# A change to a kernel

A Trainium2 kernel in raw Bass. Each change is traced through the code before it is run; then its result is given, and at the end why.

## The inputs

From the reference program:

~~~python
D_MODEL = 2048
BATCH = 1
SEQ = 256
DEPTH = 2
HEAD_DIM = 128
A_HEADS = 6
A_HALF = HEAD_DIM // 2
A_WIDTH = A_HEADS * HEAD_DIM
B_HEADS = 6
B_WIDTH = B_HEADS * HEAD_DIM
B_Q_RANK = 512
B_KV_RANK = 256
IDX_HEADS = 16
IDX_DIM = 64
TOPK_MAX = 256
C_GROUPS = 4
C_GROUP_DIM = 128
C_WIDTH = C_GROUPS * C_GROUP_DIM
CHUNK = 128
MIX_WIDTH = A_WIDTH + B_WIDTH + C_WIDTH
IN_SIZES = (A_WIDTH, A_WIDTH, A_WIDTH, B_Q_RANK, B_KV_RANK, IDX_DIM, IDX_HEADS, C_WIDTH, C_WIDTH)
IN_COLS = sum(IN_SIZES)
MEM_LEN = 256
X_HEADS = 4
X_DIM = 128
FFN_HIDDEN = ((-(-8 * D_MODEL // 3) + 255) // 256) * 256
REL_BUCKETS = 32
REL_MAX_DIST = 128
REL_HEADS = A_HEADS + B_HEADS
Q_BLOCK = 128
EPS = 1e-6
DEPTH_2 = 1
HEAD_DIM_2 = 64
N_Q_HEADS = D_MODEL // 128
N_KV_HEADS = 4
Q_PER_KV = N_Q_HEADS // N_KV_HEADS
ATTN_W = N_Q_HEADS * HEAD_DIM_2
KV_W = N_KV_HEADS * HEAD_DIM_2
WINDOW = 128
BLOCK = 128
SSM_W = D_MODEL // 2
GROUP = 16
N_GROUPS = SSM_W // GROUP
STATE = 64
NORM_EPS = 1e-6
def setup_inputs(seed=0):
    out = dict(first_inputs(seed))
    for name, value in second_inputs(seed + 1).items():
        if name != "x":
            out[name + "_2"] = value
    return out
def setup_inputs(seed=0):
    import zlib
    import numpy as np
    out = dict(_drawn_inputs(seed))
    spreads = {}
    factors = {'c_ln_g': 2.932,
     'c_ln_b': 6.368,
     'norm_w_2': 8.0,
     'q_norm_w_2': 8.0,
     'k_norm_w_2': 8.0,
     'sinks_2': 8.0,
     'A_re_2': 64.0,
     'A_im_2': 64.0,
     'log_dt_2': 64.0,
     'B_re_2': 64.0,
     'B_im_2': 64.0,
     'C_re_2': 64.0,
     'C_im_2': 64.0,
     'b_glu_2': 53.093}
    for name, (base, spread) in spreads.items():
        noise = np.random.default_rng([zlib.crc32(name.encode()), seed]).standard_normal(out[name].shape)
        drawn = base * np.exp(spread * noise) if base else spread * noise
        out[name] = __import__('jax').numpy.asarray(drawn.astype(out[name].dtype))
    for name, factor in factors.items():
        out[name] = (out[name] * factor).astype(out[name].dtype)
    return out
~~~

## The kernel

This version passes the check below. Parts that the changes do not touch are left out, as marked.

~~~python
import math
from contextlib import ExitStack
import concourse.bass as bass
import numpy as np
from concourse import mybir
F32 = mybir.dt.float32
F32R = mybir.dt.float32r
ALU = mybir.AluOpType
ACT = mybir.ActivationFunctionType
AX = mybir.AxisListType
P = 128
D = 2048
KD = D // P
T = 256
NT = T // P
L = 2
# ... lines 17 to 19 left out
FF = 5632
# ... lines 21 to 23 left out
KU = 2
W = 512
SLOTS = 4
# ... lines 27 to 31 left out
        self.unit, self.index = unit, index
        self.packed = name in PACKED or form == "F"
        self.ku = KU * W // width if self.packed else KU
        self.units = kchunks // self.ku
        self.parity, self.turn = index % 2, index // 2
        self.end = unit + self.units
        self.blocks = width // P
def plan(specs):
    groups, unit = {}, 0
# ... lines 41 to 45 left out
NJ = FF // W
# ... lines 47 to 55 left out
START = [(f"mem_{a}{l}", KD, W, form) for l in range(L) for a, form in (("k", "C"), ("v", "T"))]
MG, MU = plan(START)
LAYER = [("cq", KD, W, "T"), ("ckv", KD, 336, "T"), ("qk0", KD, W, "C"), ("qi0", 4, W, "C"), ("uv1", 2, 256, "T"),
# ... lines 59 to 61 left out
LAYER = list(halves(LAYER, FOLDED))
# ... lines 63 to 70 left out
LG, LU = plan(LAYER)
# ... lines 72 to 90 left out
def woven(groups, steps):
    units = [("unit", g, n) for g in groups for n in range(g.units)]
    out, left = [], sorted(steps, key=lambda s: s[0])
    for n in range(len(units) + 1):
        while left and left[0][0] <= n:
            out.append(left.pop(0)[1:])
# ... lines 97 to 102 stand in the diff
    for name in MIXING:
        at += LG[name].units
        ends[name] = at
    early = ("ckv", "cub", "qk1a", "qk1b", "qi0", "uq1")
# ... lines 107 to 116 left out
    for tag, at, pitch, late in (("b", ends["uk1"] + 2, 2.7, (1, 2, 3, 4)),
                                 ("a", ends["va1"] - 2.4, 2, (1, 1.35, 2.35, 3.35))):
# ... lines 119 to 151 left out
LTP = numbered(LTURNS)
# ... lines 153 to 191 left out
STURNS = [f"norm{q}" for q in range(4)] + ["rsb0", "rsb1"] + [name for step in SMIX for name in turns_of(*step)]
STURNS += [f"mix{q}" for q in range(4)]
STP = numbered(STURNS + ([] if len(STURNS) % 2 == 0 else ["end"]))
# ... lines 195 to 201 stand in the diff
    eng.sem_inc(passed, 1)
class Pos:
    def __init__(self, layer, turn=None):
        self.layer, self.turn = layer, turn
    def n(self, kind, count):
        per, step, before = COUNTS[kind] if isinstance(kind, str) else (kind, 0, 0)
        if self.layer is None:
            return count
        value = self.layer * per + (before + count)
        return value if self.turn is None or not step else self.turn * step + value
# ... lines 212 to 230 left out
def build(nc, stream, x, mem, x_cols, mem_cols, params, rows, post_g, sparams, sinks, onehot, rel, b_rows, c_pack, out,
          toep_scratch, mem_scratch, turn_scratch, map_scratch, b_scratch, u_scratch):
    ctx = ExitStack()
    with ctx:
        place = [nc.sbuf_base + (-nc.sbuf_base) % 512]
        base = place[0]
        ctx.enter_context(nc.sbuf_tensor("arena", [P, (nc.sbuf_usable_end - base) // 4 - 16], F32))
        def at_offset(name, offset, shape, dt=F32):
            return nc.alloc_sbuf_tensor_at(name, shape, dt, offset=offset)
        def sb(name, shape, dt=F32):
            here = place[0]
# ... lines 242 to 248 stand in the diff
        x_at = place[0]
        xhl = sb("xhl", [P, KD, 2, T], F32R)
        xh, xl = xhl[:, :, 0, :], xhl[:, :, 1, :]
# ... lines 252 to 256 left out
        row_at = place[0]
# ... lines 258 to 274 left out
        qp_at = place[0]
# ... lines 276 to 278 left out
        r_at = place[0]
# ... lines 280 to 299 left out
        sg = at_offset("sg", r_at, [P, NT, W])
        hm = [at_offset(f"hm{n}", r_at + 4096 * (1 + n), [P, NT, W]) for n in range(2)]
        rsb = sb("rsb", [P, T])
        rs_wide = sb("rs_wide", [P, NT, P])
        made_at = r_at + 12288
# ... lines 305 to 309 left out
        ctmp = [at_offset(f"ctmp{n}", made_at + 4096 * n, [P, 4 * NCT, 32]) for n in range(2)]
        assert made_at + 24576 <= place[0] + 4096
        b_raw = at_offset("b_raw", made_at, [P, 8 * P])
# ... lines 313 to 320 stand in the diff
        memT = at_offset("memT", qp_at, [P, KD, T])
        xT = at_offset("xT", y_at, [P, KD, T])
        memkv = at_offset("memkv", r_at + 8192, [P, L, 2, 4 * T])
# ... lines 324 to 333 left out
        r_at = qp_at + 16384
# ... lines 335 to 364 left out
        acc = [ctx.enter_context(nc.psum_tensor(f"acc{n}", [P, NT, W], F32)) for n in range(2)]
        tp = [ctx.enter_context(nc.psum_tensor(f"tp{n}", [P, 4, T], F32)) for n in range(2)]
        accC = [a[:, :, :].rearrange("p a (b t) -> p (a b) t", t=T) for a in acc]
        def sem(name):
            return ctx.enter_context(nc.semaphore(name))
        raw_loaded = [sem(f"raw_loaded{s}") for s in range(SLOTS)]
        hi_done = sem("hi_done")
        split_done = sem("split_done")
# ... lines 373 to 380 left out
        unit_used = sem("unit_used")
        acc_read = [sem(f"acc_read{n}") for n in range(2)]
# ... lines 383 to 416 left out
        x_hi = sem("x_hi")
# ... lines 418 to 448 left out
        dots_used = sem("dots_used")
        score_masked = sem("score_masked")
# ... lines 451 to 456 stand in the diff
        window_ready = sem("window_ready")
        ssm_ready = sem("ssm_ready")
# ... lines 459 to 480 left out
        whole = sem("whole")
# ... lines 482 to 497 left out
        ss, rs = small[:, 0:2], small[:, 2:4]
# ... lines 499 to 529 left out
        def take_turn(pe, pos, turn):
            pe.wait_ge(tp_read[turn % 2], pos.n("turn2", turn // 2 + 1))
            return tp[turn % 2]
        def see_turn(eng, pos, turn):
            eng.wait_ge(tp_full, pos.n("turn", turn + 1))
            return tp[turn % 2]
        def after_turn(eng, pos, turn):
            eng.wait_ge(tp_read[turn % 2], pos.n("turn2", turn // 2 + 2))
# ... lines 538 to 543 stand in the diff
        def after_group(eng, pos, g):
            eng.wait_ge(acc_read[g.parity], pos.n("acc", g.turn + 2))
        passed = sem("passed")
# ... lines 547 to 574 left out
        def _(sp):
# ... lines 576 to 579 left out
            for s in range(SLOTS):
                sp.wait_ge(split_done, s + 1)
                sp.dma_start(flat(raw[s]), stream[s * P:(s + 1) * P, :]).then_inc(raw_loaded[s], 16)
                load_mem(s + 1, max(2, 4 * s), 4 * s + 4)
            with sp.Fori(1, (MU + L * LU + SU) // SLOTS) as i:
                for s in range(SLOTS):
                    sp.wait_ge(split_done, i * SLOTS + (s + 1))
                    sp.dma_start(flat(raw[s]), stream[bass.ds((i * SLOTS + s) * P, P), :]).then_inc(raw_loaded[s], 16)
# ... lines 588 to 599 left out
        def _(pe):
            def product(pos, g, a_h, a_l, only=None, quad_ready=None, unit_ready=None, also_read=None,
                        chunk_ready=None, begin=0):
                a = (acc if g.form == "T" else accC)[g.parity]
                for n in range(begin, g.units) if only is None else (only,):
# ... lines 605 to 614 left out
                    for k in range(g.ku):
# ... lines 616 to 618 left out
                        first, final = c == 0, c == g.kchunks - 1
                        high, low = part_of(hi[s], g, k), part_of(lo[s], g, k)
                        if g.form == "T":
                            for t in range(NT):
                                o = a[:, t, 0:g.width]
                                ah, al = a_h[:, c, t * P:(t + 1) * P], a_l[:, c, t * P:(t + 1) * P]
# ... lines 625 to 660 left out
            def last_product(pos, g, a_h, a_l, also_read=None):
                early = g.units - 2
                for n in range(early):
                    product(pos, g, a_h, a_l, only=n, also_read=also_read)
                a = acc[g.parity]
                for t in range(NT):
                    for n in range(early, g.units):
                        if n == 0 and t == 0:
                            pe.wait_ge(acc_read[g.parity], pos.n("acc", g.turn + 1))
                            if also_read is not None:
                                also_read()
                        s = (g.unit + n) % SLOTS
                        if t == 0:
                            pe.wait_ge(split_done, pos.n("unit", g.unit + n + 1 + SLOTS))
                        for k in range(KU):
                            c = n * KU + k
                            ah, al = a_h[:, c, t * P:(t + 1) * P], a_l[:, c, t * P:(t + 1) * P]
                            nc.tensor.matmul(a[:, t, :], ah, hi[s][:, k, :], start=c == 0, stop=False)
                            nc.tensor.matmul(a[:, t, :], ah, lo[s][:, k, :], start=False, stop=False)
                            last = nc.tensor.matmul(a[:, t, :], al, hi[s][:, k, :], start=False,
                                                    stop=c == g.kchunks - 1)
                        if t == NT - 1:
                            last.then_inc(unit_used, 1)
                    if t == 0:
                        last.then_inc(first_tile, 1)
# ... lines 686 to 714 left out
            def transposes(pos, turn, blocks, begins=True, ends=True):
                o = take_turn(pe, pos, turn) if begins else tp[turn % 2]
                for c, t, src in blocks:
                    last = nc.tensor.transpose(o[:, c, t * P:(t + 1) * P], src, ident[:, :])
                if ends:
                    last.then_inc(tp_full, 1)
# ... lines 721 to 742 left out
                by_tile = g.form == "T"
# ... lines 744 to 878 left out
            for layer in range(L):
# ... lines 880 to 995 left out
                branch_products(pos, 0, "wo", xh, xl, lambda q: pe.wait_ge(mix_split, pos.n(4, q + 1)))
                ready = raw_start(pos, 1, "xpre", LTP, LG["xq"])
                xq, xo = LG["xq"], LG["xo0"]
# ... lines 999 to 1050 left out
                for i in range(NT):
                    x_out(1, i)
                branch_products(pos, 1, "xo", cqh, cql)
# ... lines 1054 to 1067 stand in the diff
                    product(pos, LG[f"up{j}"], xh, xl)
# ... lines 1069 to 1083 stand in the diff
            product(pos, SG["q1"], xh, xl)
            pe.wait_ge(rs_spread, pos.n(1, 1))
            for t in range(NT):
# ... lines 1087 to 1177 left out
        class Splitter:
# ... lines 1179 to 1181 left out
            def ahead(self, pos, g, limit=LU + SLOTS):
                while self.next < min(g.end + self.LEAD, limit):
                    self.split(pos, self.next)
                    self.next += 1
            def before(self, pos, g, n, limit):
                while self.next < min(g.unit + n + 1 + self.LEAD, limit):
                    self.split(pos, self.next)
                    self.next += 1
            def new_layer(self):
                self.next -= LU
# ... lines 1192 to 1202 stand in the diff
                a = see_group(act, pos, g)
                a = a[:, 0:g.blocks, :] if g.form == "C" else a[:, :, 0:g.width]
                nc.scalar.activation(out, a, func).then_inc(acc_read[g.parity], 1)
            def scaled_group(pos, g, out, func=ACT.Copy):
# ... lines 1207 to 1210 left out
                last.then_inc(acc_read[g.parity], 1)
# ... lines 1212 to 1222 left out
            def across_high(pos, tag, turns, gain, g):
                for q in range(4):
# ... lines 1225 to 1229 left out
                    last.then_inc(x_hi, 1)
# ... lines 1231 to 1238 left out
            def raw_norm(pos, k, tag, turns, gain, g):
# ... lines 1240 to 1257 left out
                else:
                    units.before(pos, g, -1, g.end)
                    act.wait_ge(tp_early, pos.n(6, 2 * k))
                    for c in range(4):
                        if c == 2:
                            see_turn(act, pos, turns[f"{tag}0"])
                        nc.scalar.activation(xh[:, c, :], o[:, c, :], ACT.Copy, scale=gain(c)).then_inc(tile_high, 2)
# ... lines 1265 to 1419 left out
            for layer in range(L):
# ... lines 1421 to 1429 left out
                for step, *at in MIX:
# ... lines 1431 to 1481 left out
                    elif step == "ix":
# ... lines 1483 to 1488 left out
                        nc.scalar.activation(lg[n % 2][:, :, 0:P * (i + 1)], o[:, :, 0:P * (i + 1)], ACT.Relu,
                                             scale=float(64 ** -0.5)).then_inc(tp_read[LTP[f"ix{i}_{b}"] % 2], 1)
# ... lines 1491 to 1520 left out
                    elif step == "mix":
# ... lines 1522 to 1528 left out
                        act.wait_ge(unit_used, pos.n("unit", LG["cub"].unit + s + 1 + SLOTS))
# ... lines 1530 to 1553 left out
                def x_high(m, i):
                    act.wait_ge(x_values, pos.n(4, 2 * m + i + 1))
                    part = values_of(i)[:, 2 * m:2 * m + 2, :]
                    nc.scalar.activation(cqh[:, 2 * m:2 * m + 2, i * P:(i + 1) * P], part, ACT.Copy).then_inc(x_hi, 1)
# ... lines 1558 to 1576 left out
                def gate(pos, j):
                    g = LG[f"gate{j}"]
                    units.ahead(pos, g)
                    a = see_group(act, pos, g)
                    if j:
                        act.wait_ge(gated, pos.n("gated", j))
                    else:
                        act.wait_ge(in_roots, pos.n("norm", 3 * NT))
                    for t in range(NT):
                        last = nc.scalar.activation(sg[:, t, :], a[:, t, :], ACT.Silu, scale=rs[:, t:t + 1])
# ... lines 1587 to 1593 stand in the diff
                    units.ahead(pos, LG[f"up{j}"])
                    downs(pos, j - 1)
                def downs(pos, j):
                    if j == NJ - 2:
                        units.ahead(pos, LG[f"down{j}_2"])
                        if layer == L - 1:
                            act.wait_ge(turns_stored[1], 16 * (NCT // 2))
# ... lines 1601 to 1614 stand in the diff
                        c = j - 2
                        makes = 0 <= c < NCT
                        if j == NJ - 1:
# ... lines 1618 to 1620 left out
                        if makes:
                            if c == 0:
                                act.wait_ge(maps_made, 1)
                            for half in range(2):
                                units.before(pos, LG[f"gate{j}"], 2 * half, LU + SLOTS)
                                act.drain()
                                for b in range(2 * half, 2 * half + 2):
                                    n = 4 * c + b
                                    nc.scalar.activation(turn_a[:, b, :], iota[:, :], ACT.Copy, scale=ssm[:, 3, n:n + 1])
                                    last = nc.scalar.activation(turn_b[:, b, :], iota[:, :], ACT.Identity,
                                                                scale=ssm[:, 5, n:n + 1], bias=round_)
                            last.then_inc(whole, 1)
                        gate(pos, j)
                        across(pos, j - 1)
                        if makes:
# ... lines 1636 to 1648 left out
                            nc.scalar.activation(cos_, cos_, ACT.Identity, scale=-1.0, bias=one_).then_inc(turned, 1)
# ... lines 1650 to 1673 left out
            def ahead(name):
                units.ahead(pos, SG[name], SU)
# ... lines 1676 to 1710 left out
            for step, *at in SMIX:
# ... lines 1712 to 1789 left out
                elif step == "b_spread":
# ... lines 1791 to 1793 left out
                    for q in range(2):
                        at_ = SC["halves"].start + q
                        last = nc.scalar.activation(wide[:, :, 64 * q:64 * q + 64], b_part[:, :, :], ACT.Copy,
                                                    scale=spar[0:96, at_:at_ + 1])
# ... lines 1798 to 1822 left out
            for n in range(2):
# ... lines 1824 to 1831 left out
                last.then_inc(acc_read[g.parity], 1)
# ... lines 1833 to 1842 left out
            mix_high(3)
            ahead("out3")
# ... lines 1845 to 1855 stand in the diff
                    dve.wait_ge(in_roots, pos.n("norm", NT * k + t + 1))
                    nc.vector.tensor_scalar(y[:, t, :], src[:, t, :], rs[:, t:t + 1], None, ALU.mult)\
                      .then_inc(in_rows, 1)
                units.before(pos, g, -1, g.end)
                for q in range(4):
                    if q >= 2:
                        units.before(pos, g, 2 * q - 4, g.end)
                    dve.wait_ge(x_hi, pos.n("hi", HIS.get(f"{tag}{q}", q) + 1))
# ... lines 1864 to 1872 left out
            def branch_out(pos, k, groups, add=False):
# ... lines 1874 to 1878 left out
                for n, g in enumerate(groups):
# ... lines 1880 to 1894 left out
                    if not add and n < 3:
                        nc.vector.tensor_tensor(part[:, 1, :], a[:, 1, :], row_gain, ALU.mult).then_inc(y_taken, 1)
                        dve.wait_ge(first_squares, pos.n(6, 3 * k + n + 1))
                        nc.vector.tensor_tensor(part[:, 0, :], a[:, 0, :], row_gain, ALU.mult)\
                          .then_inc(acc_read[g.parity], 1)
                    elif not add:
# ... lines 1901 to 1906 left out
                        if k:
                            units.before(pos, g, g.units + 1 - units.LEAD, LU + SLOTS)
                            dve.wait_ge(out_squares, pos.n(15, 5 * k + 5))
                            nc.vector.tensor_tensor(part[:, 1, :], a[:, 1, :], row_gain, ALU.mult)\
                              .then_inc(acc_read[g.parity], 1)
                    elif n < 2:
                        nc.vector.tensor_tensor(part, part, a[:, :, :], ALU.add).then_inc(acc_read[g.parity], 1)
# ... lines 1914 to 1945 left out
            def raw_norm(pos, k, tag, turns, gain, g, add=False):
                o = tp[turns[f"{tag}0"] % 2]
                def low(c, part, high):
# ... lines 1949 to 1954 left out
                by_tile = g.form == "T"
# ... lines 1956 to 2129 left out
            for layer in range(L):
# ... lines 2131 to 2323 left out
                xq, xo = LG["xq"], LG["xo0"]
                heads = accC[xq.parity]
                dve.wait_ge(unit_used, pos.n("unit", xq.unit + 6 + SLOTS))
# ... lines 2327 to 2352 left out
                def x_low(m, i):
                    dve.wait_ge(x_hi, pos.n("hi", HIS[f"xV{2 * m + i}"] + 1))
                    part = acc[xq.parity][:, i, :].rearrange("p (a b) -> p a b", b=P)[:, 2 * m:2 * m + 2, :]
                    rows_ = slice(i * P, (i + 1) * P)
                    nc.vector.tensor_tensor(cql[:, 2 * m:2 * m + 2, rows_], part,
                                            cqh[:, 2 * m:2 * m + 2, rows_].bitcast(F32), ALU.subtract).then_inc(x_split, 1)
# ... lines 2359 to 2364 left out
                dve.drain().then_inc(acc_read[xq.parity], 1)
# ... lines 2366 to 2375 left out
                branch_out(pos, 1, [LG[f"xo{n}"] for n in range(4)])
                raw_norm(pos, 2, "fpre", LTP, lambda c: pcol("f_pre_g", c), LG["gate0"])
# ... lines 2378 to 2384 stand in the diff
                    g = LG[f"up{j}"]
                    units.ahead(pos, g)
                    if j == 0:
                        nc.vector.memset(y[:, :, :], 0.0)
                        dve.wait_ge(in_roots, pos.n("norm", 3 * NT))
                    after_group(dve, pos, LG[f"gate{j}"])
                    a = see_group(dve, pos, g)
                    for t in range(NT):
                        last = nc.vector.scalar_tensor_tensor(hm[j % 2][:, t, :], a[:, t, :], rs[:, t:t + 1],
                                                              sg[:, t, :], ALU.mult, ALU.mult)
                    last.then_inc(acc_read[g.parity], 1)
                    dve.drain().then_inc(gated, 1)
                def down(pos, j):
                    for n in range(4):
                        g = LG[f"down{j}_{n}"]
                        if n == 3 and j == NJ - 2:
                            across(pos, NJ - 1)
                            units.ahead(pos, g)
                        else:
                            units.ahead(pos, g)
# ... lines 2405 to 2417 stand in the diff
                    units.next = LG[f"down{NJ - 4}_3"].end + units.LEAD
                    for j in (NJ - 2, NJ - 1):
                        hidden(pos, j)
                else:
                    def make_maps(part):
                        gain = [ssm[:, 1 + m, :].unsqueeze(2).to_broadcast([P, 4 * NCT, 32]) for m in range(2)]
                        first, other = ctmp[0][:, :, :], ctmp[1][:, :, :]
# ... lines 2425 to 2437 left out
                    for j in range(1, NJ):
# ... lines 2439 to 2444 left out
                        elif c < NCT:
                            units.before(pos, g, 3, LU + SLOTS)
                            dve.wait_ge(whole, c + 1)
# ... lines 2448 to 2470 left out
            def ahead(name):
                units.ahead(pos, SG[name], SU)
# ... lines 2473 to 2477 left out
            nc.vector.tensor_copy(rs_wide2[:, :, :], rs.unsqueeze(2).to_broadcast([P, NT, P])).then_inc(rs_spread, 1)
# ... lines 2479 to 2671 left out
            for n in range(4):
# ... lines 2673 to 2679 left out
                gate = gsv[:, :, n * W:(n + 1) * W]
# ... lines 2681 to 2701 left out
        def _(pool):
# ... lines 2703 to 2729 left out
            def load_biases(first, final):
                pool.wait_ge(toep_spread, 16)
                for b in range(first, final):
                    pool.wait_ge(unit_used, MU + 5 + 3 * b + SLOTS)
                    load_bias(b)
            for layer in range(L):
# ... lines 2736 to 2784 left out
                load_gain(0)
                norm(1)
                load_gain(1)
# ... lines 2788 to 2794 stand in the diff
            for t in range(NT):
                pool.wait_ge(in_squares, pos.n("norm", t + 1))
                roots(rs[:, t:t + 1], ss[:, t:t + 1], 1.0 / D, 1, in_roots)
            pool.dma_start(sink[:, :], sinks.to_broadcast([P, NQ])).then_inc(sink_loaded, 16)
# ... lines 2799 to 2815 left out
def units_of(w, group):
    w = np.asarray(w)
    k, width = w.shape
    assert k == group.kchunks * P and width == group.width, (group.name, w.shape)
# ... lines 2820 to 2825 stand in the diff
    sides = [w[cut:, n * half:(n + 1) * half].reshape(-1, 2 * KU, P, half).transpose(0, 2, 1, 3).reshape(-1, P, KU * W)
             for n in range(2)]
# ... lines 2828 to 2830 left out
def across(rows):
    return np.asarray(rows).T.reshape(KD, P, T).transpose(1, 0, 2).reshape(P, KD * T)
def halved(blocks):
    for name in FOLDED:
        if name in blocks:
            whole = blocks.pop(name)
            blocks[name + "a"], blocks[name + "b"] = whole[:, :W // 2], whole[:, W // 2:]
def layer_blocks(a, l):
    w_in = a["w_in"][l]
    blocks = {}
# ... lines 2841 to 2844 left out
        blocks[name] = w_in[:, lo_:hi_]
# ... lines 2846 to 2872 left out
    return np.concatenate([cols[n] for n in PC], axis=1)
# ... lines 2874 to 2876 left out
    return np.concatenate([parts[n] for n in BR])
def second_blocks(a):
    w_in, at, blocks = a["w_in_2"], 0, {}
# ... lines 2880 to 2891 left out
def second_params(a):
    state = lambda v: np.asarray(v).reshape(32, P).T
    cols = {"norm_w": columns(a["norm_w_2"]), "mem_g": columns(a["mem_g"]), "q_w": np.tile(a["q_norm_w_2"], 2)[:, None],
            "k_w": np.tile(a["k_norm_w_2"], 2)[:, None], "b_glu": columns(a["b_glu_2"]),
            "skip": columns(a["D_skip_2"]), "A_re": state(a["A_re_2"]), "A_im": state(a["A_im_2"]),
            "log_dt": state(np.repeat(a["log_dt_2"], 64)),
            "halves": np.tile(np.repeat(np.eye(2, dtype=np.float32), 16, axis=0), (4, 1))}
    return np.concatenate([cols[n] for n in SC], axis=1)
# ... lines 2900 to 2909 left out
def kernel(**inputs):
    from concourse import bacc
    from concourse.bass_utils import run_bass_kernel_spmd
    a = {n: np.asarray(v) for n, v in inputs.items()}
# ... lines 2914 to 2920 stand in the diff
        "stream": np.concatenate(stream).reshape(-1, WSLOT),
        "x": a["x"][0],
# ... lines 2923 to 2948 left out
~~~

## The check

Each version is built for the chip and then run in the instruction-level simulator with its race detector on. The run must end, and the outputs must be finite and agree with the reference within bounds. A version can fail by a data race, a semaphore race, a deadlock, NaN or inf, wrong values, a read of memory that it has not written, or a refusal by the build. The simulator fills memory that was never written with NaN and refuses most reads of bytes that still belong to an earlier tile.

## Change 1, to the kernel above

~~~diff
--- before.py
+++ after.py
@@ -97,6 +97,10 @@
         out += units[n:n + 1]
     assert not left
     return out
+QUADS = {LG[f"gate{j}"].unit + 4 * m + k: (4 * (j - 1) + m + 1, k)
+         for j in range(1, NJ) for m in range(4) for k in range(2)}
+def quad_of(pos, u):
+    return QUADS.get(u, (0, None)) if pos.layer == 0 else (0, None)
 MIX_ORDER = (2, 0, 1, 3)
 def mixing_steps():
     ends, at = {}, 0
@@ -195,7 +199,7 @@
 HIS = {n: i for i, n in enumerate(["bq", "bkv", "xV0", "xV1", "xV2", "xV3"] + [f"h{j}" for j in range(NJ)])}
 COUNTS = {"unit": (LU, 48, MU), "acc": (LN // 2, 6, len(START) // 2), "turn": (NTP, 2, len(MTP)),
           "turn2": (NTP // 2, 1, len(MTP) // 2),
-          "hi": (len(HIS), 2, 0), "gated": (NJ, 2, 0), "raw": (16 * LU // SLOTS, 16 * 48 // SLOTS, 16 * MU // SLOTS),
+          "hi": (len(HIS), 2, 0), "gated": (NJ, 2, 0), "seven": (NJ - 1, 2, 0), "quad": (4 * (NJ - 1), 8, 0), "raw": (16 * LU // SLOTS, 16 * 48 // SLOTS, 16 * MU // SLOTS),
           "norm": (3 * NT, 0, NT)}
 def hold(eng, semaphore, value, passed):
     eng.wait_ge(semaphore, value)
@@ -242,7 +246,9 @@
             place[0] += (int(np.prod(shape[1:])) * 4 + 63) // 64 * 64
             assert place[0] <= nc.sbuf_usable_end - 64, (name, place[0])
             return at_offset(name, here, shape, dt)
+        raw_at = place[0]
         raw = [sb(f"raw{s}", [P, KU, W]) for s in range(SLOTS)]
+        raw_pair = [at_offset(f"raw_pair{n}", raw_at + 8192 * n, [P, 2 * KU, W]) for n in range(2)]
         hi = [sb(f"hi{s}", [P, KU, W], F32R) for s in range(SLOTS)]
         lo = [sb(f"lo{s}", [P, KU, W], F32R) for s in range(SLOTS)]
         h = sb("h", [P, NT, D])
@@ -313,8 +319,19 @@
         b_half = [at_offset(f"b_half{n}", made_at + 4096 * (1 + n), [P, 8 * P], F32R) for n in range(2)]
         hTh = at_offset("hTh", qp_at, [P, 4, T], F32R)
         hTl = at_offset("hTl", qp_at + 4096, [P, 4, T], F32R)
-        h2h = at_offset("h2h", made_at + 16384, [P, 4, T], F32R)
-        h2l = at_offset("h2l", made_at + 20480, [P, 4, T], F32R)
+        h2h = at_offset("h2h", qp_at + 10240, [P, 4, T], F32R)
+        h2l = at_offset("h2l", row_at + (-row_at) % 512, [P, 4, T], F32R)
+        part_u = at_offset("part_u", r_at + 4096, [P, W])
+        part_v = at_offset("part_v", r_at + 8192, [P, NT, W])
+        sums_at = r_at + 12288
+        sums = at_offset("sums", sums_at, [P, 3, W])
+        sums_h = at_offset("sums_h", sums_at + 6144, [P, 3, W], F32R)
+        sums_l = at_offset("sums_l", sums_at + 12288, [P, 3, W], F32R)
+        x_whole = at_offset("x_whole", sums_at, [P, 4, 2, T])
+        x_mixed = at_offset("x_mixed", sums_at + 8192, [P, 4, 4, P])
+        x_mixed_h = at_offset("x_mixed_h", sums_at + 18432, [P, 4, 4, P], F32R)
+        x_mixed_l = at_offset("x_mixed_l", sums_at + 26624, [P, 4, 4, P], F32R)
+        assert sums_at + 34816 <= nc.sbuf_usable_end - 64
         toep = at_offset("toep", bias_at, [12, TOEP])
         oneh = at_offset("oneh", bias_at + 6144, [32, TOEP])
         relt = at_offset("relt", bias_at + 7680, [32, 12])
@@ -451,6 +468,14 @@
         mix_hi = sem("mix_hi")
         mix_split = sem("mix_split")
         gated = sem("gated")
+        sums_made = sem("sums_made")
+        sums_high = sem("sums_high")
+        mixed_made = sem("mixed_made")
+        mixed_high = sem("mixed_high")
+        mixed_done = sem("mixed_done")
+        part_copied = sem("part_copied")
+        gate_sums = sem("gate_sums")
+        gate_acts = sem("gate_acts")
         out_stored = sem("out_stored")
         par2_loaded = sem("par2_loaded")
         sink_loaded = sem("sink_loaded")
@@ -538,6 +563,18 @@
         def see_group(eng, pos, g):
             eng.wait_ge(unit_used, pos.n("unit", g.end + SLOTS))
             return (acc if g.form == "T" else accC)[g.parity]
+        def after_units(eng, pos, j, n):
+            eng.wait_ge(unit_used, pos.n("unit", LG[f"gate{j}"].unit + n + SLOTS))
+        def seven_banks(j):
+            g, up = LG[f"gate{j}"], LG[f"up{j}"]
+            first, second = acc[g.parity], acc[up.parity]
+            late, early = [tp[(LTP["h0"] + n) % 2][:, :, :].rearrange("p (a b) t -> p a (b t)", b=2) for n in range(2)]
+            return {"p1": first[:, 0, :], "q6": first[:, 1, :], "q5": second[:, 0, :], "q7": second[:, 1, :],
+                    "p2": early[:, 0, :], "q3": early[:, 1, :], "q4": late[:, 0, :], "q8": late[:, 1, :]}
+        def hidden_halves(layer, j):
+            if layer == 0:
+                return (h2h, h2l) if j % 2 else (hTh, hTl)
+            return (h2h, h2l) if j == NJ - 1 else (hTh, hTl)
         def qk_part(name):
             first = 4 * int(name[2]) + 2 * "ab".index(name[3])
             return (QA if first < HA else kaT)[:, first % HA:first % HA + 2, :]
@@ -1054,14 +1091,73 @@
                 ready = raw_start(pos, 2, "fpre", LTP, LG["gate0"])
                 def across(pos, j):
                     pe.wait_ge(gated, pos.n("gated", j + 1))
-                    transposes(pos, LTP[f"h{j}"], [(c, t, hm[j % 2][:, t, c * P:(c + 1) * P])
+                    src = hm[j % 2] if layer else hm[0]
+                    transposes(pos, LTP[f"h{j}"], [(c, t, src[:, t, c * P:(c + 1) * P])
                                                    for c in range(4) for t in range(NT)])
                 def down(pos, j):
                     after_turn(pe, pos, LTP[f"h{j}"])
                     for n in range(4):
-                        if n == 3 and j == NJ - 2:
+                        if n == 3 and j == NJ - 2 and layer:
                             across(pos, NJ - 1)
-                        product(pos, LG[f"down{j}_{n}"], hTh, hTl)
+                        elif n == 2 and not layer:
+                            across(pos, j + 1)
+                        product(pos, LG[f"down{j}_{n}"], *hidden_halves(layer, j))
+                def three(o, ah, al, b, start, stop):
+                    nc.tensor.matmul(o, ah, b[0], start=start, stop=False)
+                    nc.tensor.matmul(o, ah, b[1], start=False, stop=False)
+                    return nc.tensor.matmul(o, al, b[0], start=False, stop=stop)
+                def seven(pos, j, n, o, enter=None):
+                    s, m = (LG[f"gate{j}"].unit + 2 * n) % SLOTS, n // 2
+                    begin, end = n == 0, n == 6
+                    near, far = slice(0, P), slice(P, 2 * P)
+                    b11, b21 = [(hi[s][:, k, :], lo[s][:, k, :]) for k in range(KU)]
+                    b22, t4 = [(hi[s + 1][:, k, :], lo[s + 1][:, k, :]) for k in range(KU)]
+                    t1, t3, t2 = [(sums_h[:, k, :], sums_l[:, k, :]) for k in range(3)]
+                    mixed = [(x_mixed_h[:, k, m, :], x_mixed_l[:, k, m, :]) for k in range(4)]
+                    pe.wait_ge(split_done, pos.n("unit", LG[f"gate{j}"].unit + 2 * n + 1 + SLOTS))
+                    three(o["p1"], xh[:, 2 * n, near], xl[:, 2 * n, near], b11, begin, end)
+                    three(o["p2"], xh[:, 2 * n + 1, near], xl[:, 2 * n + 1, near], b21, begin, False).then_inc(unit_used, 1)
+                    pe.wait_ge(split_done, pos.n("unit", LG[f"gate{j}"].unit + 2 * n + 2 + SLOTS))
+                    if n == 0 and j == 1:
+                        pe.wait_ge(mixed_done, 1)
+                    three(o["q3"], *mixed[0], b22, begin, False)
+                    three(o["q6"], *mixed[2], t2, begin, end)
+                    if enter is not None:
+                        enter()
+                    three(o["q5"], *mixed[1], t1, begin, end)
+                    three(o["q7"], *mixed[3], t3, begin, end)
+                    if n == 0:
+                        after_turn(pe, pos, LTP[f"h{j - 1}"])
+                    three(o["q4"], xh[:, 2 * n + 1, far], xl[:, 2 * n + 1, far], t4, begin, False).then_inc(unit_used, 1)
+                def eight(pos, j, n, o):
+                    for k, (top, bottom) in enumerate((("p2", "q4"), ("q3", "q8"))):
+                        u = LG[f"gate{j}"].unit + 2 * n + k
+                        s = u % SLOTS
+                        pe.wait_ge(split_done, pos.n("unit", u + 1 + SLOTS))
+                        for t, name in enumerate((top, bottom)):
+                            part = slice(t * P, (t + 1) * P)
+                            for c in range(KU):
+                                place_ = 1 - c if k else c
+                                last = three(o[name], xh[:, 2 * n + c, part], xl[:, 2 * n + c, part],
+                                             (hi[s][:, place_, :], lo[s][:, place_, :]),
+                                             name == "q8" and n == 1 and c == 0, n == 7 and c == 1)
+                        last.then_inc(unit_used, 1)
+                def gate_up(pos, j, begin=False):
+                    g, up = LG[f"gate{j}"], LG[f"up{j}"]
+                    o = seven_banks(j)
+                    def enter():
+                        if begin:
+                            across(pos, 0)
+                        pe.wait_ge(acc_read[up.parity], pos.n("acc", up.turn + 1))
+                    pe.wait_ge(acc_read[g.parity], pos.n("acc", g.turn + 1))
+                    if begin:
+                        after_turn(pe, pos, LTP["fpre2"])
+                        after_turn(pe, pos, LTP["fpre3"])
+                    else:
+                        after_turn(pe, pos, LTP[f"h{j - 1}"])
+                    for n in range(0, 8, 2):
+                        seven(pos, j, n, o, None if n else enter)
+                        eight(pos, j, n + 1, o)
                 def hidden(pos, j):
                     product(pos, LG[f"gate{j}"], xh, xl)
                     across(pos, j - 1)
@@ -1069,15 +1165,28 @@
                     down(pos, j - 1)
                 product(pos, LG["gate0"], xh, xl, chunk_ready=ready, begin=4 // KU)
                 product(pos, LG["up0"], xh, xl)
-                with pe.Fori(0, (NJ - 1) // 2 - 1) as turn:
+                if layer:
+                    with pe.Fori(0, (NJ - 1) // 2 - 1) as turn:
+                        for j in (1, 2):
+                            hidden(Pos(layer, turn), j)
+                    for j in (NJ - 2, NJ - 1):
+                        hidden(pos, j)
+                else:
                     for j in (1, 2):
-                        hidden(Pos(layer, turn), j)
-                for j in (NJ - 2, NJ - 1):
-                    hidden(pos, j)
+                        gate_up(pos, j, j == 1)
+                        down(pos, j - 1)
+                    with pe.Fori(1, (NJ - 1) // 2 - 1) as turn:
+                        for j in (1, 2):
+                            gate_up(Pos(layer, turn), j)
+                            down(Pos(layer, turn), j - 1)
+                    for j in (NJ - 2, NJ - 1):
+                        gate_up(pos, j)
+                        down(pos, j - 1)
                 after_turn(pe, pos, LTP[f"h{NJ - 1}"])
+                halves_ = hidden_halves(layer, NJ - 1)
                 for n in range(3):
-                    product(pos, LG[f"down{NJ - 1}_{n}"], h2h, h2l)
-                last_product(pos, LG[f"down{NJ - 1}_3"], h2h, h2l)
+                    product(pos, LG[f"down{NJ - 1}_{n}"], *halves_)
+                last_product(pos, LG[f"down{NJ - 1}_3"], *halves_)
             pos = Pos(L)
             ready = raw_start(pos, 0, "norm", STP, SG["q0"])
             product(pos, SG["q0"], xh, xl, chunk_ready=ready, begin=4 // KU)
@@ -1192,11 +1301,15 @@
         @block.scalar
         def _(act):
             def split(pos, u):
-                s = u % SLOTS
+                s, (quad, part) = u % SLOTS, quad_of(pos, u)
                 act.wait_ge(raw_loaded[s], pos.n("raw", 16 * (u // SLOTS + 1)))
                 act.wait_ge(unit_used, pos.n("unit", u + 1))
+                if part == 1:
+                    act.wait_ge(sums_made, pos.n("quad", quad))
                 w = width_of(pos, u)
                 nc.scalar.activation(hi[s][:, :, 0:w], raw[s][:, :, 0:w], ACT.Copy).then_inc(hi_done, 1)
+                if part == 1:
+                    nc.scalar.activation(sums_h[:, :, :], sums[:, :, :], ACT.Copy).then_inc(sums_high, 1)
             units = Splitter(split)
             def copy_group(pos, g, out, func=ACT.Copy):
                 units.ahead(pos, g)
@@ -1587,7 +1700,20 @@
                     last.then_inc(acc_read[g.parity], 1)
                 def across(pos, j):
                     o = see_turn(act, pos, LTP[f"h{j}"])
-                    nc.scalar.activation((h2h if j == NJ - 1 else hTh)[:, :, :], o[:, :, :], ACT.Copy).then_inc(x_hi, 1)
+                    nc.scalar.activation(hidden_halves(layer, j)[0][:, :, :], o[:, :, :], ACT.Copy).then_inc(x_hi, 1)
+                def gate_up(pos, j):
+                    units.before(pos, LG[f"gate{j}"], 13, LU + SLOTS)
+                    act.wait_ge(gated, pos.n("gated", j))
+                    after_units(act, pos, j, 14)
+                    nc.scalar.activation(sg[:, 0, :], seven_banks(j)["p1"], ACT.Copy).then_inc(part_copied, 1)
+                    units.ahead(pos, LG[f"up{j}"])
+                    act.wait_ge(gate_sums, pos.n("seven", j))
+                    for t in range(NT):
+                        last = nc.scalar.activation(sg[:, t, :], sg[:, t, :], ACT.Silu, scale=rs[:, t:t + 1])
+                    last.then_inc(gate_acts, 1)
+                    units.ahead(pos, LG[f"down{j - 1}_1"])
+                    across(pos, j)
+                    units.ahead(pos, LG[f"down{j - 1}_3"])
                 def hidden(pos, j):
                     gate(pos, j)
                     across(pos, j - 1)
@@ -1601,14 +1727,19 @@
                         across(pos, NJ - 1)
                     units.ahead(pos, LG[f"down{j}_3"])
                 gate(pos, 0)
+                if layer < L - 1:
+                    units.before(pos, LG["up0"], 2, LU + SLOTS)
+                    act.wait_ge(mixed_made, 1)
+                    nc.scalar.activation(x_mixed_h[:, :, :, :], x_mixed[:, :, :, :], ACT.Copy).then_inc(mixed_high, 1)
                 units.ahead(pos, LG["up0"])
                 if layer < L - 1:
+                    across(pos, 0)
                     with act.Fori(0, (NJ - 1) // 2 - 1) as turn:
                         for j in (1, 2):
-                            hidden(Pos(layer, turn), j)
+                            gate_up(Pos(layer, turn), j)
                     units.next = LG[f"down{NJ - 4}_3"].end + units.LEAD
                     for j in (NJ - 2, NJ - 1):
-                        hidden(pos, j)
+                        gate_up(pos, j)
                 else:
                     act.dma_start(craw[:, :, :, :].rearrange("p m s w -> p (m s w)"), c_pack).then_inc(craw_loaded, 16)
                     for j in range(1, NJ):
@@ -1845,11 +1976,25 @@
         @block.vector
         def _(dve):
             def split(pos, u):
-                s = u % SLOTS
+                s, (quad, part) = u % SLOTS, quad_of(pos, u)
+                if part == 0:
+                    for n in range(2):
+                        dve.wait_ge(raw_loaded[s + n], pos.n("raw", 16 * (u // SLOTS + 1)))
+                    b = raw_pair[s // 2]
+                    nc.vector.tensor_tensor(sums[:, 0:2, :], b[:, 0:3:2, :], b[:, 3:4, :].to_broadcast([P, 2, W]), ALU.add)
+                    dve.drain()
+                    nc.vector.tensor_tensor(sums[:, 2, :], sums[:, 0, :], b[:, 2, :], ALU.add)
+                    dve.drain()
+                    nc.vector.tensor_tensor(b[:, 3, :], sums[:, 2, :], b[:, 1, :], ALU.add).then_inc(sums_made, 1)
                 dve.wait_ge(hi_done, pos.n("unit", u + 1))
                 w = width_of(pos, u)
-                nc.vector.tensor_tensor(lo[s][:, :, 0:w], raw[s][:, :, 0:w], hi[s][:, :, 0:w].bitcast(F32),
-                                        ALU.subtract).then_inc(split_done, 1)
+                last = nc.vector.tensor_tensor(lo[s][:, :, 0:w], raw[s][:, :, 0:w], hi[s][:, :, 0:w].bitcast(F32),
+                                               ALU.subtract)
+                if part == 1:
+                    dve.wait_ge(sums_high, pos.n("quad", quad))
+                    last = nc.vector.tensor_tensor(sums_l[:, :, :], sums[:, :, :], sums_h[:, :, :].bitcast(F32),
+                                                   ALU.subtract)
+                last.then_inc(split_done, 1)
             units = Splitter(split)
             def norm(pos, k, tag, turns, gain, src, g, keep=None):
                 for t in range(NT):
@@ -2378,7 +2523,7 @@
                 def across(pos, j):
                     dve.wait_ge(x_hi, pos.n("hi", HIS[f"h{j}"] + 1))
                     o = tp[LTP[f"h{j}"] % 2]
-                    high, low = (h2h, h2l) if j == NJ - 1 else (hTh, hTl)
+                    high, low = hidden_halves(layer, j)
                     nc.vector.tensor_tensor(low[:, :, :], o[:, :, :], high[:, :, :].bitcast(F32), ALU.subtract)\
                       .then_inc(tp_read[LTP[f"h{j}"] % 2], 1)
                 def gate(pos, j):
@@ -2405,13 +2550,68 @@
                         a = see_group(dve, pos, g)
                         nc.vector.tensor_tensor(y[:, :, n * W:(n + 1) * W], y[:, :, n * W:(n + 1) * W], a[:, :, :],
                                                 ALU.add).then_inc(acc_read[g.parity], 1)
+                        if n == 1 and not layer:
+                            across(pos, j + 1)
+                def mix_inputs():
+                    def whole(halves_):
+                        return halves_.rearrange("p (m c) t -> p m c t", c=4)[:, :, 0:2, :]
+                    units.ahead(pos, LG["gate0"])
+                    for c in range(2):
+                        nc.vector.tensor_tensor(x_whole[:, :, c, :], whole(xh)[:, :, c, :].bitcast(F32),
+                                                whole(xl)[:, :, c, :].bitcast(F32), ALU.add)
+                    units.before(pos, LG["up0"], 0, LU + SLOTS)
+                    dve.drain()
+                    a11, a21 = [x_whole[:, :, 0, t * P:(t + 1) * P] for t in range(NT)]
+                    a12, a22 = [x_whole[:, :, 1, t * P:(t + 1) * P] for t in range(NT)]
+                    nc.vector.tensor_tensor(x_mixed[:, 3, :, :], a21, a11, ALU.subtract)
+                    nc.vector.tensor_tensor(x_mixed[:, 1, :, :], a21, a22, ALU.subtract)
+                    dve.drain()
+                    nc.vector.tensor_tensor(x_mixed[:, 2, :, :], a22, x_mixed[:, 3, :, :], ALU.subtract)
+                    dve.drain()
+                    nc.vector.tensor_tensor(x_mixed[:, 0, :, :], a12, x_mixed[:, 2, :, :], ALU.subtract)\
+                      .then_inc(mixed_made, 1)
+                    units.before(pos, LG["up0"], 2, LU + SLOTS)
+                    dve.wait_ge(mixed_high, 1)
+                    nc.vector.tensor_tensor(x_mixed_l[:, :, :, :], x_mixed[:, :, :, :], x_mixed_h[:, :, :, :].bitcast(F32),
+                                            ALU.subtract).then_inc(mixed_done, 1)
+                    dve.drain()
+                if layer == 0:
+                    mix_inputs()
                 gate(pos, 0)
                 if layer < L - 1:
+                    def gate_up(pos, j):
+                        g, up = LG[f"gate{j}"], LG[f"up{j}"]
+                        o = seven_banks(j)
+                        units.before(pos, g, 13, LU + SLOTS)
+                        dve.wait_ge(part_copied, pos.n("seven", j))
+                        after_units(dve, pos, j, 14)
+                        nc.vector.tensor_tensor(part_u[:, :], o["q6"], sg[:, 0, :], ALU.subtract)\
+                          .then_inc(acc_read[g.parity], 1)
+                        dve.drain()
+                        nc.vector.tensor_tensor(part_v[:, 0, :], part_u[:, :], o["q5"], ALU.add)
+                        nc.vector.tensor_tensor(sg[:, 1, :], part_u[:, :], o["q7"], ALU.add)
+                        dve.drain()
+                        nc.vector.tensor_tensor(part_v[:, 1, :], part_v[:, 0, :], o["q7"], ALU.add)\
+                          .then_inc(acc_read[up.parity], 1)
+                        units.before(pos, g, 14, LU + SLOTS)
+                        after_units(dve, pos, j, 15)
+                        nc.vector.tensor_tensor(sg[:, 0, :], sg[:, 0, :], o["p2"], ALU.add)
+                        nc.vector.tensor_tensor(sg[:, 1, :], o["q4"], sg[:, 1, :], ALU.subtract)
+                        dve.drain().then_inc(gate_sums, 1)
+                        units.ahead(pos, up)
+                        after_units(dve, pos, j, 16)
+                        nc.vector.tensor_tensor(part_v[:, 0, :], part_v[:, 0, :], o["q3"], ALU.add)
+                        nc.vector.tensor_tensor(part_v[:, 1, :], part_v[:, 1, :], o["q8"], ALU.add)
+                        dve.drain()
+                        dve.wait_ge(gate_acts, pos.n("seven", j))
+                        for t in range(NT):
+                            nc.vector.scalar_tensor_tensor(hm[0][:, t, :], part_v[:, t, :], rs[:, t:t + 1], sg[:, t, :],
+                                                           ALU.mult, ALU.mult)
+                        dve.drain().then_inc(gated, 1)
                     def hidden(pos, j):
-                        units.ahead(pos, LG[f"gate{j}"])
-                        across(pos, j - 1)
-                        gate(pos, j)
+                        gate_up(pos, j)
                         down(pos, j - 1)
+                    across(pos, 0)
                     with dve.Fori(0, (NJ - 1) // 2 - 1) as turn:
                         for j in (1, 2):
                             hidden(Pos(layer, turn), j)
@@ -2788,7 +2988,7 @@
                 norm(2)
                 load_gain(2)
                 if layer + 1 < L:
-                    after_turn(pool, pos, LTP["fpre3"])
+                    pool.wait_ge(unit_used, pos.n("unit", LG[f"down{NJ - 2}_3"].end + SLOTS))
                     load_parameters((layer + 1) * P, layer + 1)
             pos = Pos(L)
             pool.wait_ge(h_quads, pos.n(24, 8))
@@ -2820,6 +3020,10 @@
     out = np.zeros((group.units, P, group.ku, KU * W // group.ku), w.dtype)
     out[..., :width] = w.reshape(group.units, group.ku, P, width).transpose(0, 2, 1, 3)
     return out.reshape(group.units, P, KU * W)
+PAIRED = tuple(f"gate{j}" for j in range(1, NJ))
+def paired_units(gate, up, group):
+    swapped = np.asarray(up).reshape(group.units, KU, P, W)[:, ::-1].reshape(-1, W)
+    return np.stack([units_of(gate, group), units_of(swapped, group)], axis=1).reshape(-1, P, KU * W)
 def split_units(w, group):
     half, cut = group.width // 2, group.kchunks // 2 * P
     top = w[:cut].reshape(-1, KU, P, group.width).transpose(0, 2, 1, 3).reshape(-1, P, KU * W)
@@ -2914,7 +3118,11 @@
     stream = [units_of(a["x_wkv"][l][:, n].reshape(D, W), MG[f"mem_{'kv'[n]}{l}"]) for l in range(L) for n in range(2)]
     for l in range(L):
         blocks = layer_blocks(a, l)
-        stream += [(split_units if name == "xq" else units_of)(blocks[name], g) for name, g in LG.items()]
+        for name, g in LG.items():
+            if l == 0 and name in PAIRED:
+                stream.append(paired_units(blocks[name], blocks["up" + name[4:]], g))
+            elif l or "gate" + name[2:] not in PAIRED or name[:2] != "up":
+                stream.append((split_units if name == "xq" else units_of)(blocks[name], g))
     second = second_blocks(a)
     stream += [units_of(second[name], g) for name, g in SG.items() if g.units]
     arrays = {
~~~

### Trace

**1. The hunks in order.**
- `QUADS`/`quad_of` mark units 4m and 4m+1 of gate1..gate10 in layer 0.
- `COUNTS` gains "seven" (step 2) and "quad" (step 8).
- `raw_pair` aliases two 4096-byte raw slots. `h2h` moves to `qp_at + 10240` and `h2l` to `row_at`. `part_u`, `part_v`, `sums*` and `x_mixed*` are laid over the r region.
- Eight semaphores are added, with the helpers `after_units`, `seven_banks` and `hidden_halves`.
- PE gets `seven`, `eight` and `gate_up`, and `across(j+1)` at n == 2 of layer 0's `down`.
- ACT and DVE get the quad split and `gate_up`, and DVE gets `mix_inputs`. DVE's `down` gains an `across(pos, j + 1)` after n == 1.
- Pool loads the next parameters later. The host interleaves gate and up units and swaps up's chunks.

**2. Is the algebra right?** The raw rows are b11, b21, b22, b12.
- `sums` holds b11+b12, b22+b12 and b11+b12+b22, and row 3 becomes the sum of all four.
- `x_mixed` 3, 1, 2, 0 are a21-a11, a21-a22, a22-a21+a11 and a12-a22+a21-a11.
- u = q6-p1. Then u+q5 = a11·b12+(a11+a22-a21)·b22, and adding q3 gives a11·b12+a12·b22.
- u+q5+q7 = a21·b12+a22·b22.
- q4-(u+q7) = a21·b11+a22·b21, and p1+p2 gives the remaining block.

`eight` adds with the same signs, and `place_ = 1 - c if k` undoes the host swap. The values agree.

**3. Start flags and banks.** p1, q6, q5 and q7 fill the four acc banks; p2, q3, q4 and q8 fill the four tp banks. Each starts once: q8 at n == 1, the rest at n == 0. Unit 15 writes q3 and q8 while DVE, after 15 units, reads p2 and q4 in the other banks. Every DVE operation takes at most one PSUM input. No collision is seen here.

**4. Can `sums_h` or `sums_l` be overwritten under PE?** ACT's part-1 split of unit u waits `pos.n("unit", u + 1)`. With the SLOTS offset that means unit u-4 is used. PE attaches that increment to q4, after q6, q5 and q7. DVE waits `hi_done` and `sums_high` before `sums_l`. ACT reads row 3 of the pair only after `sums_made`. Closed.

**5. `x_mixed` against `sums`.** `sums_h` and `sums_l` overlap `x_mixed`. DVE waits `mixed_high`, writes `x_mixed_l` and drains before it can split gate1, and ACT's `sums_h` follows `sums_made`. The reads of `xl` in `mix_inputs` follow splits whose `hi_done` depends on PE having used gate0's units. LEAD's value is left out; the look-ahead form fits SLOTS.

**6. Slots and counts over the loop.** The printed step is 48 units per two j: 8+8+8 each. Quad numbers 1..8 plus 8·turn match, and the look-ahead into j = 3 gives 9 plus 8·turn. `acc_read` of gate gets one increment (`part_u`) and that of up gets one (`part_v[:, 1]`). These agree.

**7. Who runs `across(j)` in layer 0, first trips?** PE runs across(0) in `enter`, then across(1) in down(0) at n == 2, and across(2) in down(1). ACT runs across(0) before the loop and across(j) in each `gate_up`. DVE runs across(0) before the loop, and down(j-1) after n == 1 runs across(j). That is one each. `hidden_halves` alternates, so across(1) writes h2 while down(0) reads hT. Order holds.

**8. Middle trip, deadlock question.** PE's across(j) needs `gated`. DVE reaches it through `gate_acts`, which ACT gives after `gate_sums`. DVE raises `gate_sums` before `units.ahead(pos, up)`. ACT's `units.ahead(down{j-1}_1)` needs only units PE can use before its across(j). No cycle is found.

**9. Last trip.** After the loop, `hidden(9)` calls down(8) and `hidden(10)` calls down(9), where j == NJ - 2. PE's old special case was narrowed: `if n == 3 and j == NJ - 2 and layer:`. Was DVE's? Its `down` still prints

`if n == 3 and j == NJ - 2:`
`    across(pos, NJ - 1)`

with no layer test, and no diff line touches it. The new `if n == 1 and not layer: across(pos, j + 1)` also runs at j = 9. So DVE executes across(10) twice in layer 0.

**10. What the second call does.** Its wait on `x_hi` is already met. It reads tp of h10 again, rewrites `hTl` (j = 10 is even in layer 0) and adds a second increment to `tp_read`.

PE passes `after_turn(pe, pos, LTP["h10"])` on the first call's increment, then runs down10_0 with `hTh, hTl`. Could another wait hold it? Its accumulator has the parity of down9_2, and DVE raises that `acc_read` before the second across. Its split units, with a four-unit lead, were finished by `units.ahead` for down9_2. So nothing orders the second write of `hTl` against PE's reads of it. The rewritten values are identical, but the accesses are unordered.

**11. After that.** `tp_read` of h10's parity stays one too high. In layer 1 every `take_turn` on that parity can pass one reading early, so PE may write a tp buffer while ACT or DVE still reads it. PE, ACT and DVE run independently, so this is another unordered access and a possible bank collision. The surplus only loosens waits, so it causes no hang.

**12. Remaining places.** Pool's `load_parameters` waits for the end of down9_3, the last reader of `h2l` in layer 0. What else lives at `row_at`, at `qp_at + 10240` and beyond `made_at + 24576` is left out. `part_u` over `hm[0]` is written after 14 units of the next gate, behind PE's transposes.

**13. Weighing.** The algebra and the quad handshakes hold. The fault met first is the repeated DVE across(10) at the end of layer 0: an unordered write of `hTl` against PE's down10 products, followed by tp buffers released one turn early in layer 1. A semaphore complaint is possible but follows from the same line. The forecast is a data race.

Verdict before the run: it fails with a data race (chance of passing: 5 in 100).

### Result

The version read memory that it had not written, or went out of bounds.

~~~text
RuntimeError: Attempt to read data for sbuf tensor raw_pair0_53 (id: 11) accessed memory that's potentially conflicting with
  - raw0_49 (line 243, 
~~~

## Trying a fix

The message names a read through `raw_pair0_53` of bytes held by `raw0_49`, made at line 243; its remaining text is cut. The change laid `raw_pair` over `raw`, while SP still fills the slots through `flat(raw[s])`. DVE's part-0 split waits for both loads, then reads `b[:, 0:3:2, :]` and row 3 through the alias. That read comes before anything is written through `raw_pair`, so waiting longer cannot help. The repair must use the tensors that own the bytes: pair rows 0, 1 are `raw[s]` rows 0, 1, and pair rows 2, 3 are `raw[s + 1]` rows 0, 1. The fourth sum must also be stored through `raw[s + 1]`, which both splits read. Both pair tensors go. Separately, steps 9 to 11's repeated DVE `across(10)` would follow; its old branch gets the layer test.

~~~diff
--- before.py
+++ after.py
@@ -247,7 +247,5 @@
             assert place[0] <= nc.sbuf_usable_end - 64, (name, place[0])
             return at_offset(name, here, shape, dt)
-        raw_at = place[0]
         raw = [sb(f"raw{s}", [P, KU, W]) for s in range(SLOTS)]
-        raw_pair = [at_offset(f"raw_pair{n}", raw_at + 8192 * n, [P, 2 * KU, W]) for n in range(2)]
         hi = [sb(f"hi{s}", [P, KU, W], F32R) for s in range(SLOTS)]
         lo = [sb(f"lo{s}", [P, KU, W], F32R) for s in range(SLOTS)]
@@ -1981,10 +1979,11 @@
                     for n in range(2):
                         dve.wait_ge(raw_loaded[s + n], pos.n("raw", 16 * (u // SLOTS + 1)))
-                    b = raw_pair[s // 2]
-                    nc.vector.tensor_tensor(sums[:, 0:2, :], b[:, 0:3:2, :], b[:, 3:4, :].to_broadcast([P, 2, W]), ALU.add)
+                    for n in range(2):
+                        nc.vector.tensor_tensor(sums[:, n, :], raw[s + n][:, 0, :], raw[s + 1][:, 1, :], ALU.add)
                     dve.drain()
-                    nc.vector.tensor_tensor(sums[:, 2, :], sums[:, 0, :], b[:, 2, :], ALU.add)
+                    nc.vector.tensor_tensor(sums[:, 2, :], sums[:, 0, :], raw[s + 1][:, 0, :], ALU.add)
                     dve.drain()
-                    nc.vector.tensor_tensor(b[:, 3, :], sums[:, 2, :], b[:, 1, :], ALU.add).then_inc(sums_made, 1)
+                    nc.vector.tensor_tensor(raw[s + 1][:, 1, :], sums[:, 2, :], raw[s][:, 1, :], ALU.add)\
+                      .then_inc(sums_made, 1)
                 dve.wait_ge(hi_done, pos.n("unit", u + 1))
                 w = width_of(pos, u)
@@ -2543,5 +2542,5 @@
                     for n in range(4):
                         g = LG[f"down{j}_{n}"]
-                        if n == 3 and j == NJ - 2:
+                        if n == 3 and j == NJ - 2 and layer:
                             across(pos, NJ - 1)
                             units.ahead(pos, g)
~~~

Every raw byte is now loaded, read and rewritten through its own slot tensor, so the refused read disappears. The two first sums touch separate rows, and the drains and the single `sums_made` increment remain. The layer test removes the surplus `tp_read` increment. No space is added. The remaining risk is an overlap in left-out storage, or an unordered access that the early stop hid; those keep the forecast short of certain. Chance of passing: 72 in 100.

The patched version passed the check.

The run confirms both repairs together; neither was tested alone, and the patched version was not run on a chip. The try's "made at line 243" must not be taken of the read: the number stands beside `raw0_49`, the conflicting tensor, and gives no place for the read. For the refused read the patch only quiets the check: the same bytes are read, added and stored under the slots' own names, with no added wait. The layer test is the part that repairs a slip a chip could meet. The patch gives up `raw_pair`'s broadcast addition for two additions and keeps the rest of the change.

## Why change 1 failed

The check's statement gives the deciding rule: most reads of bytes still held by another tensor are refused, however well they are ordered. Before the change, SP, ACT and DVE all named these bytes `raw[s]`. DVE already waited on `raw_loaded[s + n]` for both slots, and the Trainium skill says the full 16 means the data has landed. A chip would therefore have read the right bytes; for this fault only the checker objects.

The trace in hindsight. Step 1 noted that "`raw_pair` aliases two 4096-byte raw slots", and no later step asked who writes those bytes under that name. Step 2 took "The raw rows are b11, b21, b22, b12" as readable. Setting `flat(raw[s])` in SP's DMA beside `b = raw_pair[s // 2]` in DVE's split, under the check's stated rule, showed the refusal before the run.

Steps 9 to 11 describe a real slip, the DVE `across(pos, NJ - 1)` repeated in layer 0. The failing run did not reach it, since the refused read comes at the first gate1 quad. Step 13 was therefore wrong to call it the fault met first and to forecast a data race. The patched version lacks it, through `if n == 3 and j == NJ - 2 and layer:`. Step 10 did not prove the race on `hTl`. It used "a four-unit lead" although step 5 had said that LEAD's value is left out. With a lead of two units, down10_0's splits could all follow the second write on DVE. The surplus `tp_read` increment does not depend on the lead.

To carry over. When a change lays a second named tensor over live storage to get a wider view, check that the bytes are written under the name that reads them. In this simulator most reads through the other name are refused even when correctly ordered, while reads through the tensor that was written pass.
